# A change to a kernel

A Trainium2 kernel in raw Bass. Each change is traced through the code before it is run; then its result is given, and at the end why.

## The inputs

From the reference program:

~~~python
D_MODEL = 1024
BATCH = 1
SEQ = 256
DEPTH = 1
N_BRANCH = 4
BRANCH_WIDTH = 512
RWKV_HEADS = 8
RWKV_HEAD_DIM = BRANCH_WIDTH // RWKV_HEADS
RWKV_DECAY_RANK = 64
RWKV_ICL_RANK = 64
RWKV_VALUE_RANK = 32
RWKV_GATE_RANK = 128
RWKV_LNX_EPS = 64e-5
HGRN_HEADS = 4
HGRN_HEAD_DIM = BRANCH_WIDTH // HGRN_HEADS
MLSTM_HEADS = 4
MLSTM_HEAD_DIM = BRANCH_WIDTH // MLSTM_HEADS
CHUNK = 64
LRU_BLOCKS = 8
LRU_BLOCK_DIM = BRANCH_WIDTH // LRU_BLOCKS
LRU_C = 8.0
CONV_WIDTH = 4
N_EXPERTS = 32
TOP_K = 4
D_EXPERT = 1024
SWIGLU_LIMIT = 7.0
SWIGLU_ALPHA = 1.702
EXPERT_BLOCK = 128
D_PLE = 256
LN_EPS = 1e-5
NORM_EPS = 1e-6
DEEPNORM_ALPHA = (2 * DEPTH) ** 0.25
DEEPNORM_BETA = (8 * DEPTH) ** -0.25
RWKV_SPLITS = (BRANCH_WIDTH, BRANCH_WIDTH, BRANCH_WIDTH, RWKV_DECAY_RANK, RWKV_ICL_RANK, RWKV_GATE_RANK)
RWKV_COLS = 3 * BRANCH_WIDTH + RWKV_DECAY_RANK + RWKV_ICL_RANK + RWKV_GATE_RANK
HGRN_COLS = 4 * BRANCH_WIDTH
MLSTM_COLS = 4 * BRANCH_WIDTH + 2 * MLSTM_HEADS
def setup_inputs(seed=0):
    out = dict(first_inputs(seed))
    for name, value in second_inputs(seed + 1).items():
        if name != "x":
            out[name + "_2"] = value
    return out
def setup_inputs(seed=0):
    import zlib
    import numpy as np
    out = dict(_drawn_inputs(seed))
    spreads = {}
    factors = {'rwkv_w2': 2.7,
     'rwkv_lnx_b': 3.67,
     'mlstm_conv_b': 3.399,
     'mlstm_i_bias': 200.0,
     'lru_bx': 7.214,
     'lru_ba': 8.0,
     'expert_b_gu': 4.614,
     'expert_b_down': 3.439,
     'ev_a_q_norm_2': 8.0,
     'ev_a_k_norm_2': 8.0,
     'od_c_q_norm_2': 8.0,
     'od_c_k_norm_2': 8.0,
     'od_c_sinks_2': 8.0,
     'od_d_scale_2': 3.005}
    for name, (base, spread) in spreads.items():
        noise = np.random.default_rng([zlib.crc32(name.encode()), seed]).standard_normal(out[name].shape)
        drawn = base * np.exp(spread * noise) if base else spread * noise
        out[name] = jnp.asarray(drawn.astype(out[name].dtype))
    for name, factor in factors.items():
        out[name] = (out[name] * factor).astype(out[name].dtype)
    return out
~~~

## The kernel

This version passes the check below. Parts that the changes do not touch are left out, as marked.

~~~python
from contextlib import ExitStack
import numpy as np
import concourse.bass as bass
from concourse import mybir
F32 = mybir.dt.float32
ALU = mybir.AluOpType
ACT = mybir.ActivationFunctionType
AX = mybir.AxisListType
P = 128
T1 = 256
META = 16
T2 = T1 + META
# ... lines 13 to 17 left out
CHUNK_TILES = 32
# ... lines 19 to 22 left out
RC = 16
# ... lines 24 to 92 left out
N_COLS = _n
def constants():
    i = np.arange(P)
    c = {}
    c["eye"] = np.eye(P)
    c["ones"] = np.ones((P, P))
# ... lines 99 to 105 stand in the diff
            rot[h + 32 + d, h + d] = -1.0
            rot[h + d, h + 32 + d] = 1.0
    c["rot"] = rot
    t = np.arange(T1)
# ... lines 110 to 120 stand in the diff
        levels.append((i[:, None] // b == i[None] // b) * (i[:, None] % b < half) * (i[None] % b >= half) * 1.0)
    c["hgrn_levels"] = np.concatenate(levels, 1)
    c["mlstm_mask"] = np.concatenate([np.where((i[:, None] + s) <= t[None], 0.0, NEG) for s in (0, P)], 1)
    c["row_select"] = np.concatenate([(i == h)[:, None] * np.ones((1, P)) for h in range(4)], 1)
    tok = np.arange(T2)
    ck = (tok + 48) // 64
    qi = [np.minimum(q0 + i, T2 - 1) for q0, _ in Q3]
    c["dsa_mask"] = np.concatenate([np.where(ck[None] <= ck[q][:, None], 0.0, NEG) for q in qi], 1)
    c["swa_mask"] = np.concatenate([
        np.where((tok[None] < META) | ((ck[None] >= 1) & (ck[None] <= ck[q][:, None]) & (ck[None] >= ck[q][:, None] - 2)),
                 0.0, NEG) for q in qi], 1)
    c["ret_mask"] = np.concatenate([(q[:, None] <= tok[None]) * 1.0 for q in qi], 1)
    inv = 1.0 / (10000.0 ** (np.arange(0, 64, 2, dtype=np.float32) / np.float32(64)))
    ang = tok.astype(np.float32)[None] * inv.astype(np.float32)[i % 32][:, None]
    c["cos"], c["sin"] = np.cos(ang), np.sin(ang)
    lg = np.log(1.0 - 2.0 ** (-5.0 - np.arange(8)))
    hd = 2 * np.arange(4)[None] + (i // 64)[:, None]
    c["ret_q"] = np.exp(tok[None, None] * lg[hd][:, :, None]).reshape(P, -1)
    c["ret_k"] = (np.exp(-tok[None, None] * lg[hd][:, :, None]) * 64 ** -0.5).reshape(P, -1)
    c["pool_inv"] = np.concatenate([every / np.minimum(tok + 1, w) for w in (2, 4, 8, 16)], 1)
# ... lines 141 to 147 stand in the diff
              "odd": ["swa_mask", "pool_inv"]}
class Signal:
    def __init__(self, sem, count=0):
        self.sem, self.posts, self.takes, self.turn, self.turn_post = sem, count, count, None, None
        self.start = count
    def reader(self):
        return Signal(self.sem, self.start)
    def post(self):
        self.posts += 1
        return self.sem, 1
    def take(self, n=1):
        self.takes += n
        return self.sem, self._value(self.takes, self.turn)
    def posted(self):
        return self.sem, self._value(self.posts, self.turn_post)
# ... lines 163 to 165 left out
    def begin(self, i, per, posts=False):
        if posts:
            self.turn_post, self._p0 = (i, per), self.posts
        else:
            self.turn, self._t0 = (i, per), self.takes
    def end(self, times, posts=False):
        if posts:
            per, self.turn_post = self.turn_post[1], None
            assert self.posts - self._p0 == per, (self.sem, "posts", self.posts - self._p0, per)
            self.posts = self._p0 + per * times
        else:
            per, self.turn = self.turn[1], None
            assert self.takes - self._t0 == per, (self.sem, "takes", self.takes - self._t0, per)
            self.takes = self._t0 + per * times
# ... lines 180 to 182 left out
    for q, (posts, takes) in zip(signals, saved):
        q.posts, q.takes = posts, takes
class Weights:
    def __init__(self, ring, loaded, used):
        self.ring, self.loaded, self.used, self.at, self.pending, self.turn = ring, loaded, used, 0, None, None
    def take(self, pe, n=1):
        chunk, place = divmod(self.at, CHUNK_TILES)
        slot = chunk % SLOTS
        assert place + n <= CHUNK_TILES
        if place == 0:
            uses = chunk // SLOTS + 1
            if self.turn is not None:
                uses = self.turn[0] * self.turn[1] + uses
            pe.wait_ge(self.loaded[slot], uses * 16)
            assert self.pending is None
            if chunk:
                self.pending = (chunk - 1) % SLOTS
        self.at += n
        return self.ring[:, slot, place * P:(place + n) * P]
class Kernel:
    pass
def new_signal(K, name):
    sem, count = K.spare.pop() if K.spare else (K.new_semaphore(name), 0)
    K.counts.append(Signal(sem, count))
    return K.counts[-1]
def recycle(K):
    K.spare += [(s.sem, s.posts) for s in K.counts if s.takes in (s.start, s.posts)]
    K.counts = []
def matmul(K, out, lhsT, rhs, start, stop, signal=None):
    ins = K.nc.tensor.matmul(out, lhsT, rhs, start=start, stop=stop)
    if signal is not None:
        ins.then_inc(*signal.post())
    elif K.weights.pending is not None:
        ins.then_inc(K.weights.used[K.weights.pending], 1)
        K.weights.pending = None
    return ins
def stream_linear(K, pe, n_out, x, k_tiles, tokens, ready, free, banks=(0, 1, 2, 3)):
# ... lines 220 to 233 left out
def flat(ap):
    return ap.rearrange("p a t -> p (a t)")
def linker(eng, chain):
    def then(ins):
        ins.then_inc(*chain.post())
        eng.wait_ge(*chain.posted())
    return then
class Norm:
    def __init__(self, K, st, name, x, out, lhsT, count, eps, mean=True, whole=False, banks=(4, 5)):
        self.K, self.x, self.out, self.lhsT, self.count, self.eps, self.mean, self.whole = \
# ... lines 244 to 254 left out
    def _parts(self):
        if self.whole:
            return [(self.banks[0], 0, self.t)]
        per = 512 // self.t
# ... lines 259 to 278 left out
    def dve(self, dve, chain, last):
        K, c = self.K, 1.0 / self.count
        if self.mean:
            dve.drain().then_inc(*self.given.post())
            if self.whole:
                dve.wait_ge(*self.summed.take())
                dve.tensor_scalar(self.rstd[:, :], K.bank[self.banks[0]][:, 0:self.t], c, None, ALU.mult).then_inc(*chain.post())
                dve.wait_ge(*chain.posted())
                mean = self.rstd[:, :].rearrange("p (a t) -> p a t", a=1).to_broadcast([P, self.n, self.t])
                dve.tensor_tensor(out=self.out, in0=self.x, in1=mean, op=ALU.subtract).then_inc(*chain.post())
            else:
                parts = self._parts()
                dve.wait_ge(*self.summed.take(len(parts)))
                for b, i, m in parts:
                    dve.scalar_tensor_tensor(out=flat(self.out[:, i:i + m, :]), in0=K.bank[b][:, 0:m * self.t], scalar=-c,
                                             in1=flat(self.x[:, i:i + m, :]), op0=ALU.mult, op1=ALU.add).then_inc(*chain.post())
            dve.wait_ge(*chain.posted())
            src = self.out
        else:
            src = self.x
        dve.tensor_tensor(out=self.sq[:, :, :], in0=src, in1=src, op=ALU.mult).then_inc(*self.given.post())
        parts = self._parts()
        dve.wait_ge(*self.summed.take(len(parts)))
        for b, i, m in parts:
# ... lines 303 to 305 left out
            ins.then_inc(*(self.var if (b, i, m) == parts[-1] else chain).post())
        dve.wait_ge(*self.root.take())
        dve.reciprocal(self.rstd[:, :], self.rstd[:, :]).then_inc(*chain.post())
        dve.wait_ge(*chain.posted())
# ... lines 310 to 312 left out
        dve.tensor_tensor(out=self.out, in0=src, in1=r, op=ALU.mult).then_inc(*last.post())
# ... lines 314 to 338 left out
def load(K, pairs):
    @K.block.gpsimd
    def _(pool):
        for dst, src in pairs:
            pool.dma_start(dst, src).then_inc(K.small_loaded, 16)
    K.small_loads += len(pairs)
def log_sigmoid(K, st, name, x, out):
# ... lines 346 to 350 left out
    def act_log(act, chain):
        act.wait_ge(*abs_ready.take())
        act.activation(a[:, :], a[:, :], ACT.Exp, scale=-1.0).then_inc(*chain.post())
        act.wait_ge(*chain.posted())
# ... lines 355 to 360 left out
def rwkv_branch(K):
    nc, block, bank, col = K.nc, K.block, K.bank, K.col
    T = T1
    y = K.y_branch[:, 0]
    with ExitStack() as st:
        def sb(name, shape):
            return st.enter_context(nc.sbuf_tensor("rwkv_" + name, shape, F32))
        con = load_constants(K, st, "rwkv")
        w2a2, g2 = sb("w2a2", [P, W]), sb("g2", [P, W])
        load(K, [(w2a2[:, :], K.dram["rwkv_w2a2"]), (g2[:, :], K.dram["rwkv_g2"])])
# ... lines 371 to 378 stand in the diff
        with ExitStack() as middle:
            tw, sg, av, lw, kk, nrm, en = (middle.enter_context(nc.sbuf_tensor("rwkv_" + n, shape, F32)) for n, shape in (
                ("tanh_w", [64, T]), ("sig_g", [P, T]), ("a", [P, 4, T]), ("log_w", [P, 4, T]), ("kk", [P, 4, T]),
                ("kk_norm", [P, 4, T]), ("exp_neg", [P, 4, T])))
        bonus = sq
        r, k, v = zs[:, 0:4, :], zs[:, 4:8, :], zs[:, 8:12, :]
        z_ready, z_free, _ = new_signal(K, "rw_z_ready"), new_signal(K, "rw_z_free"), None
        z_sb = z_free.reader()
# ... lines 387 to 391 left out
        link, alink, gates_in_dve = new_signal(K, "rw_dve_chain"), new_signal(K, "rw_act_chain"), new_signal(K, "rw_low_rank_shifted")
        @block.tensor
        def _(pe):
# ... lines 395 to 408 left out
            for q in range(2):
                matmul(K, bank[q][:, :], K.con["ones_pair"][:, :], flat(sq[:, 2 * q:2 * q + 2, :]), True, True, ss_ready)
# ... lines 411 to 414 left out
        def _(act):
            for j in range(14):
                act.wait_ge(*z_ready.take())
                act.activation(z[:, j, 1:T + 1], bank[j % 4][:, 0:T], ACT.Copy).then_inc(*z_free.post())
# ... lines 419 to 421 left out
            for j in range(12):
# ... lines 423 to 428 left out
                else:
                    act.activation(g[:, q, :], bank[j % 4][:, 0:T], ACT.Copy).then_inc(*lora_free.post())
            act.drain().then_inc(*lora_out.post())
            act.wait_ge(*sums_ready.take())
            act.activation(flat(en[:, :, :]), flat(lsum[:, :, :]), ACT.Exp, scale=-1.0).then_inc(*alink.post())
            act.wait_ge(*alink.posted())
            act.activation(flat(ew[:, :, :]), flat(lsum[:, :, :]), ACT.Exp).then_inc(*alink.post())
            act.activation(flat(lprev[:, :, :]), flat(lprev[:, :, :]), ACT.Exp).then_inc(*exps_ready.post())
            act.wait_ge(*ss_ready.take(2))
            for q in range(2):
                act.activation(flat(nrm[:, 2 * q:2 * q + 2, :]), bank[q][:, :], ACT.Sqrt).then_inc(*(nrm_ready if q else alink).post())
        @block.vector
        def _(dve):
# ... lines 442 to 445 left out
            for j in range(14):
# ... lines 447 to 456 left out
                dve.wait_ge(*(link if j < 12 else shifted if j == 12 else gates_in_dve).posted())
            dve.wait_ge(*lora_out.take())
            then(dve.tensor_scalar(flat(lw[:, :, :]), flat(lw[:, :, :]), -float(np.exp(-0.5)), None, ALU.mult))
            for q in range(4):
                ins = dve.tensor_tensor_scan(out=lsum[:, q, :], data0=con["restart_rwkv"][:, :], data1=lw[:, q, :],
                                             initial=0.0, op0=ALU.mult, op1=ALU.add)
                then(ins)
            dve.tensor_tensor(out=lprev[:, :, :], in0=lsum[:, :, :], in1=lw[:, :, :], op=ALU.subtract).then_inc(*sums_ready.post())
            for q in range(4):
                then(dve.tensor_scalar(kk[:, q, :], k[:, q, :], col("rwkv_k_k", q), None, ALU.mult))
# ... lines 467 to 472 stand in the diff
            then(dve.reciprocal(nrm[:, :, :], nrm[:, :, :]))
            then(dve.tensor_tensor(out=nrm[:, :, :], in0=kk[:, :, :], in1=nrm[:, :, :], op=ALU.mult))
            dve.wait_ge(*exps_ready.take())
            then(dve.scalar_tensor_tensor(out=at[:, :, :], in0=nrm[:, :, :], scalar=-1.0, in1=lprev[:, :, :], op0=ALU.mult, op1=ALU.mult))
            then(dve.tensor_tensor(out=bt[:, :, :], in0=nrm[:, :, :], in1=av[:, :, :], op=ALU.mult))
            then(dve.tensor_tensor(out=bt[:, :, :], in0=bt[:, :, :], in1=en[:, :, :], op=ALU.mult))
            then(dve.tensor_tensor(out=rt[:, :, :], in0=r, in1=ew[:, :, :], op=ALU.mult))
            then(dve.tensor_tensor(out=kk[:, :, :], in0=r, in1=kt[:, :, :], op=ALU.mult))
            for q in range(4):
                ins = dve.tensor_scalar(kk[:, q, :], kk[:, q, :], col("rwkv_r_k", q), None, ALU.mult)
                if q < 3:
                    then(ins)
                else:
                    ins.then_inc(*rk_ready.post())
            then(dve.tensor_tensor(out=kt[:, :, :], in0=kt[:, :, :], in1=en[:, :, :], op=ALU.mult))
# ... lines 488 to 494 stand in the diff
        def _(pe):
            ln.pe(pe)
        @block.scalar
        def _(act):
            ln.act(act)
        @block.vector
        def _(dve):
            then = linker(dve, link)
            ln.dve(dve, link, normed)
            dve.wait_ge(*normed.posted())
            for q in range(4):
                then(dve.tensor_scalar(y[:, q, :], y[:, q, :], col("rwkv_lnx_g", q), col("rwkv_lnx_b", q), ALU.mult, ALU.add))
# ... lines 507 to 647 stand in the diff
    y = K.y_branch[:, 1]
    with ExitStack() as st:
        def sb(name, shape):
            return st.enter_context(nc.sbuf_tensor("hgrn_" + name, shape, F32))
        con = load_constants(K, st, "hgrn")
# ... lines 653 to 665 left out
        link, alink = new_signal(K, "hg_dve_chain"), new_signal(K, "hg_act_chain")
        dve_abs, act_log, dve_log = log_sigmoid(K, st, "hg", flat(f[:, :, :]), flat(lf[:, :, :]))
        rms = Norm(K, st, "hg", y, y, K.con["ones"][:, :], P, 1e-6, mean=False)
        @block.tensor
        def _(pe):
            stream_linear(K, pe, 12, lambda kt: K.x[:, kt, 0:T], DT, T, z_ready, z_free)
            stream_tokens(K, pe, lambda kt: K.x[:, kt, :], [(0, P), (P, P)], 4, v_ready, v_free, (4, 5))
            for level in range(9):
                pe.wait_ge(*level_ready.take())
                if level < 8:
                    for h in range(4):
                        for b in range(2):
                            at = h * T + b * P
# ... lines 679 to 695 left out
        def _(act):
            for j in range(12):
                act.wait_ge(*z_ready.take())
                dst, fn = [(q, ACT.Silu), (f, ACT.Copy), (g, ACT.Silu)][j // 4]
                act.activation(dst[:, j % 4, :], bank[j % 4][:, 0:T], fn).then_inc(*z_free.post())
            for b in range(2):
                act.wait_ge(*v_ready.take())
                act.activation(v[:, b, :], bank[4 + b][:, :], ACT.Copy).then_inc(*v_free.post())
            act.wait_ge(*z_free.posted())
            act.activation(flat(k[:, :, :]), flat(f[:, :, :]), ACT.Sigmoid, scale=-1.0).then_inc(*inputs.post())
            act_log(act, alink)
            for level in range(1, 9):
                act.wait_ge(*diffs.take())
                half, size = 2 ** level // 2, 2 ** level
# ... lines 710 to 714 left out
        def add_level(dve, then, level):
            dve.wait_ge(*level_done.take())
            mask = con["hgrn_levels"][:, level * P:(level + 1) * P].rearrange("p (a t) -> p a t", a=1).to_broadcast([P, 4, P]) if level < 8 else None
            for b in range(2):
                src = bank[b + 2 * (level % 2)][:, :].rearrange("p (a t) -> p a t", t=P)
# ... lines 720 to 727 left out
        def _(dve):
# ... lines 729 to 735 left out
            dve.wait_ge(*cum.posted())
# ... lines 737 to 740 left out
            for level in range(9):
                half, size = 2 ** level // 2, 2 ** level
# ... lines 743 to 745 left out
                else:
                    def halves(x):
# ... lines 748 to 751 left out
                    dve.tensor_tensor(out=halves(ek[:, :])[0], in0=middle, in1=left, op=ALU.subtract).then_inc(*diffs.post())
# ... lines 753 to 763 left out
            dve.wait_ge(*normed.posted())
# ... lines 765 to 774 left out
def mlstm_branch(K):
    nc, block, bank, col = K.nc, K.block, K.bank, K.col
    T = T1
    y = K.y_branch[:, 2]
    with ExitStack() as st:
        def sb(name, shape):
            return st.enter_context(nc.sbuf_tensor("mlstm_" + name, shape, F32))
        con = load_constants(K, st, "mlstm")
# ... lines 783 to 790 left out
        rows = sb("rows", [4, 2, T])
# ... lines 792 to 799 left out
        rows_ready, minus_m, em, bc_ready, bc_done = (new_signal(K, "ml_" + n) for n in ("rows_ready", "m", "exp_m", "rows_everywhere", "rows_copied"))
        arg_ready, w_ready, s_ready, s_done, h_ready, h_done, normed = \
            (new_signal(K, "ml_" + n) for n in ("arg", "weights", "products", "scores", "sums", "sums_read", "normed"))
        link, alink, fdone = new_signal(K, "ml_dve_chain"), new_signal(K, "ml_act_chain"), new_signal(K, "ml_log_f")
# ... lines 804 to 806 left out
        def _(pe):
# ... lines 808 to 814 left out
            pe.wait_ge(*rows_ready.take())
            for b in range(2):
                nc.tensor.transpose(bank[0][:, 4 * b:4 * b + 4], gs[:, b * P:(b + 1) * P], K.con["eye"][0:4, 0:4])
# ... lines 818 to 837 left out
        def _(act):
            for j in range(12):
                act.wait_ge(*z_ready.take())
                if j < 8:
                    act.activation(z[:, j, 3:T + 3], bank[j % 4][:, 0:T], ACT.Copy).then_inc(*z_free.post())
                else:
                    act.activation(o[:, j - 8, :], bank[j % 4][:, 0:T], ACT.Sigmoid).then_inc(*z_free.post())
            for b in range(2):
                act.wait_ge(*v_ready.take())
                act.activation(v[:, b, :], bank[4 + b][:, :], ACT.Copy).then_inc(*v_free.post())
# ... lines 848 to 854 left out
            act.activation(rows[:, 1, :], rows[:, 1, :], ACT.Exp).then_inc(*em.post())
            act.wait_ge(*convolved.take())
            act.activation(flat(qk[:, :, :]), flat(qk[:, :, :]), ACT.Silu).then_inc(*alink.post())
            act.wait_ge(*alink.posted())
            act.activation(flat(qk[:, 4:8, :]), flat(qk[:, 4:8, :]), ACT.Copy, scale=P ** -0.5).then_inc(*qk_ready.post())
# ... lines 860 to 866 left out
        def _(dve):
# ... lines 868 to 874 left out
            dve.wait_ge(*fdone.posted())
# ... lines 876 to 880 left out
            dve.tensor_tensor(out=rows[:, 1, :], in0=rows[:, 0, :], in1=fc[:, :], op=ALU.subtract).then_inc(*minus_m.post())
            dve.wait_ge(*em.take())
            dve.drain().then_inc(*rows_ready.post())
# ... lines 884 to 908 left out
            dve.wait_ge(*normed.posted())
# ... lines 910 to 913 left out
def lru_branch(K):
    nc, block, bank, col = K.nc, K.block, K.bank, K.col
    T = T1
    y = K.y_branch[:, 3]
    with ExitStack() as st:
        def sb(name, shape):
            return st.enter_context(nc.sbuf_tensor("lru_" + name, shape, F32))
# ... lines 921 to 930 left out
        link, alink, ldone = new_signal(K, "lr_dve_chain"), new_signal(K, "lr_act_chain"), new_signal(K, "lr_lambda")
# ... lines 932 to 944 left out
        def _(act):
            act_log(act, alink)
            for j in range(8):
                act.wait_ge(*z_ready.take())
                if j < 4:
                    act.activation(z[:, j, 3:T + 3], bank[j % 4][:, 0:T], ACT.Copy).then_inc(*z_free.post())
# ... lines 951 to 990 left out
def merge(K):
    nc, block, bank, col = K.nc, K.block, K.bank, K.col
    T = T1
    with ExitStack() as st:
        def sb(name, shape):
            return st.enter_context(nc.sbuf_tensor("merge_" + name, shape, F32))
        gate, prod = sb("gate", [P, 2, T]), sb("product", [P, 2, T])
# ... lines 998 to 1000 left out
        link = new_signal(K, "mg_dve_chain")
# ... lines 1002 to 1031 left out
        def _(dve):
            then = linker(dve, link)
            for i in range(4 * DT):
# ... lines 1035 to 1037 left out
                dst = merged[:, d, :] if n == 0 else prod[:, i % 2, :]
# ... lines 1039 to 1057 left out
def router_and_ple(K):
    nc, block, bank = K.nc, K.block, K.bank
    T = T1
    with ExitStack() as st:
        def sb(name, shape):
            return st.enter_context(nc.sbuf_tensor("router_" + name, shape, F32))
# ... lines 1064 to 1070 left out
        lg_ready, shifted, exps, gates_rows, turned, gates_ready = \
            (new_signal(K, "rt_" + n) for n in ("logits", "top", "exps", "gates", "turned", "gates_in_place"))
        chosen, placed, rows_ready, rows_done = (new_signal(K, "rt_" + n) for n in ("chosen", "places", "token_rows", "rows_copied"))
        con = load_constants(K, st, "router")
# ... lines 1075 to 1077 left out
        link = new_signal(K, "rt_dve_chain")
# ... lines 1079 to 1091 left out
                        ins = nc.tensor.transpose(bank[4 + half][:, k * P:(k + 1) * P], K.x[:, 4 * half + k, b * P:(b + 1) * P], K.con["eye"][:, :])
# ... lines 1093 to 1095 left out
            nc.tensor.matmul(bank[6][:, 0:NE], con["before"][:, :], K.chosen[:, 0, 0:NE], start=True, stop=True)
            nc.tensor.matmul(bank[6][:, NE:2 * NE], K.con["ones"][:, :], K.chosen[:, 0, 0:NE], start=True, stop=False)
            nc.tensor.matmul(bank[6][:, NE:2 * NE], con["before"][:, :], K.chosen[:, 1, 0:NE], start=False, stop=True)
# ... lines 1099 to 1103 left out
                ins = nc.tensor.transpose(bank[4][0:NE, b * P:(b + 1) * P], K.gates_rows[:, b, 0:NE], K.con["eye"][:, :])
# ... lines 1105 to 1162 left out
def experts(K):
    nc, block, bank = K.nc, K.block, K.bank
    T, S, HW = T1, SLOTS_SMALL, D // 2
    with ExitStack() as st:
        def sb(name, shape):
            return st.enter_context(nc.sbuf_tensor("expert_" + name, shape, F32))
        con = load_constants(K, st, "experts")
# ... lines 1170 to 1176 left out
        gate, sg, h = sb("gate_part", [P, 4, HW]), sb("sigmoid", [P, 4, HW]), sb("hidden", [P, 4, HW])
# ... lines 1178 to 1184 left out
        rows = (slice(0, S), slice(S, 2 * S))
        def both(eng, i, signals, body):
            tokens = eng.value_load(K.load_of[0:1, bass.ds(i, 1)], min_val=0, max_val=T)
            saved, at, pending = counters(signals), K.weights.at, K.weights.pending
# ... lines 1189 to 1218 left out
        def _(pe):
            eye = K.con["eye"][:, :]
# ... lines 1221 to 1270 left out
            posted = [gathered, xt_ready, gate_ready, up_ready, ht_ready, y_ready, out_ready]
# ... lines 1272 to 1329 left out
                dve.tensor_copy(sel[:, :], K.con["eye"][0:NE, e].to_broadcast([NE, P])).then_inc(*sel_ready.post())
# ... lines 1331 to 1397 left out
def second_norm(K):
    nc, block, bank, col = K.nc, K.block, K.bank, K.col
    with ExitStack() as st:
        ln = Norm(K, st, "l2", K.acc[:, :, :], K.acc[:, :, :], K.con["ones"][:, :], D, 1e-5, whole=True)
        link, normed = new_signal(K, "l2_dve_chain"), new_signal(K, "l2_normed")
        load(K, [(K.x[:, :, 0:META], K.dram["meta"])])
        loads = 16 * K.small_loads
        turned = new_signal(K, "l2_turned")
# ... lines 1406 to 1432 left out
    normed, hn_ready, link = new_signal(K, name + "_normed"), new_signal(K, name + "_hn"), new_signal(K, name + "_dve_chain")
# ... lines 1434 to 1443 left out
def swiglu(K, gain, layer):
    nc, block, bank = K.nc, K.block, K.bank
    T = T2
    name = f"{gain[:4]}_{layer}"
    with ExitStack() as st:
        def sb(n, shape):
            return st.enter_context(nc.sbuf_tensor(name + n, shape, F32))
# ... lines 1451 to 1488 left out
    def __init__(self, K, st, name, q, k, v, mask, out, sink=None):
        self.K, self.q, self.k, self.v, self.mask, self.out, self.sink = K, q, k, v, mask, out, sink
        sb = lambda n, s: st.enter_context(K.nc.sbuf_tensor(name + n, s, F32))
# ... lines 1492 to 1494 left out
        self.s_ready, self.max_ready, self.e_ready, self.p_ready, self.t_ready, self.pt_ready, self.o_ready, self.o_free, self.chain, self.ac = \
# ... lines 1496 to 1500 left out
        K, nc, bank = self.K, self.K.nc, self.K.bank
# ... lines 1502 to 1511 left out
                ins = nc.tensor.transpose(bank[2 + n % 2][0:kn, kt * P:kt * P + qn], self.p[0:qn, n % 2, k0:k0 + kn], K.con["eye"][0:qn, 0:qn])
# ... lines 1513 to 1523 left out
        K, bank = self.K, self.K.bank
# ... lines 1525 to 1539 left out
        K, bank = self.K, self.K.bank
        then = linker(dve, self.chain)
# ... lines 1542 to 1560 left out
def even_mixer(K):
    nc, block, bank, col = K.nc, K.block, K.bank, K.col
    T = T2
    with ExitStack() as outer:
        def sb(st, name, shape):
            return st.enter_context(nc.sbuf_tensor("even_" + name, shape, F32))
# ... lines 1567 to 1570 left out
        with ExitStack() as st:
# ... lines 1572 to 1616 left out
            def _(act):
                scalar(act)
                for j in range(29):
                    dst = aqk[:, j, :] if j < 8 else iq[:, j - 8, :] if j < 13 else bq[:, j - 13, :] if j < 21 else bg[:, j - 21, :]
                    act.wait_ge(*z_ready.take())
                    act.activation(dst, bank[j % 4][:, 0:T], ACT.Silu if j >= 21 else ACT.Copy).then_inc(*z_free.post())
                for half in range(3):
                    for b, (t0, tn) in enumerate(Q3):
                        act.wait_ge(*v_ready.take())
                        dst = av[0:tn, b, :] if half == 0 else bv[0:tn, b, (half - 1) * 512:half * 512]
# ... lines 1627 to 1632 left out
            def _(dve):
# ... lines 1634 to 1642 left out
                for qt, (q0, qn) in enumerate(Q3):
                    s = score[0:qn, qt, :]
                    for h in range(8):
                        dve.wait_ge(*ix_ready.take())
                        dst = s if h == 0 else r[0:qn, h % 2, :]
# ... lines 1648 to 1654 left out
                    src = s
                    for _ in range(TOPK2 // 8):
                        then(dve.max(top[0:qn, :], src))
                        then(dve.match_replace(work[0:qn, :], in_to_replace=top[0:qn, :], in_values=src, imm_value=-3e38))
                        src = work[0:qn, :]
# ... lines 1660 to 1674 left out
def retention(K, outer, bqk, bg, bv, y):
    nc, block, bank = K.nc, K.block, K.bank
    T = T2
    with ExitStack() as st:
        def sb(name, shape):
            return st.enter_context(nc.sbuf_tensor("ret_" + name, shape, F32))
        con = load_constants(K, st, "ret")
# ... lines 1682 to 1684 left out
        r_ready, r_free, rotated, s_ready, s_sb, o_ready, o_free, link, normed = \
# ... lines 1686 to 1748 left out
    block, bank = K.block, K.bank
# ... lines 1750 to 1759 left out
def odd_mixer(K):
    nc, block, bank, col = K.nc, K.block, K.bank, K.col
    T = T2
    with ExitStack() as st:
        def sb(name, shape):
            return st.enter_context(nc.sbuf_tensor("odd_" + name, shape, F32))
        con = load_constants(K, st, "odd")
# ... lines 1767 to 1776 left out
        z_ready, z_free, v_ready, v_free, link = (new_signal(K, "od_" + n) for n in ("z_ready", "z_free", "v_ready", "v_free", "chain"))
# ... lines 1778 to 1813 left out
        def _(dve):
# ... lines 1815 to 1830 left out
            for j in range(4):
                src = dx[:, j, :]
                for step in range(j + 1):
                    dst = (s0, s1)[step % 2]
                    sh = 2 ** step
                    then(dve.tensor_tensor(out=dst[:, PAD:PAD + T], in0=src[:, PAD:PAD + T], in1=src[:, PAD - sh:PAD + T - sh], op=ALU.add))
                    src = dst[:, :]
# ... lines 1838 to 1854 left out
def build(nc, upto=len(STAGES)):
    K = Kernel()
    K.nc = nc
# ... lines 1858 to 1862 left out
    K.dram = {n: dram("in_" + n, s) for n, s in SMALL.items()}
    K.const_dram = {n: dram("const_" + n, v.shape) for n, v in constants().items()}
    out = dram("out_t", (P, DT, T1), "ExternalOutput")
    with ExitStack() as ctx:
        def sb(name, shape):
            return ctx.enter_context(nc.sbuf_tensor(name, shape, F32))
        sem = lambda name: ctx.enter_context(nc.semaphore(name))
        K.new_semaphore, K.spare, K.counts = sem, [], []
        K.bank = [ctx.enter_context(nc.psum_tensor(f"bank{i}", [P, 512], F32)) for i in range(8)]
        ring = sb("weight_ring", [P, SLOTS, CHUNK_TILES * P])
        K.x = sb("x", [P, DT, T2])
        K.cols = sb("columns_sb", [P, N_COLS])
        K.col = lambda name, j: K.cols[:, COL_AT[name] + j:COL_AT[name] + j + 1]
        loaded = [sem(f"weights_loaded{i}") for i in range(SLOTS)]
        used = [sem(f"weights_used{i}") for i in range(SLOTS)]
        K.weights = Weights(ring, loaded, used)
        K.small_loaded, K.small_loads = sem("small_loaded"), 0
        K.x_loaded, K.cols_loaded, K.stage_done, stored = sem("x_loaded"), sem("cols_loaded"), sem("stage_done"), sem("stored")
        K.stages = 0
        K.block = ctx.enter_context(nc.Block())
# ... lines 1883 to 1893 left out
        K.con = {c: sb("c_" + c, [P, K.const_dram[c].shape[1]]) for c in CONST_SETS["all"]}
# ... lines 1895 to 1899 left out
        with ExitStack() as moe:
            K.gates = moe.enter_context(nc.sbuf_tensor("gates", [NE, T1], F32))
            K.chosen, K.gates_rows, K.place = (moe.enter_context(nc.sbuf_tensor(n, [P, 2, NE + 1], F32)) for n in ("chosen", "gate_rows", "place"))
# ... lines 1903 to 1917 left out
def layout(inputs):
    a = {k: np.asarray(v) for k, v in inputs.items()}
    kt = lambda w: w.reshape(-1, P, w.shape[-1]).transpose(1, 0, 2)
    ev = a["ev_w_in_2"][0]
    od = a["od_w_in_2"][0]
    src = {"ev_ik": np.concatenate([ev[:, 2048:2112]] * 2, 1),
           "od_ck": np.concatenate([od[:, 512:576]] * 2 + [od[:, 576:640]] * 2, 1)}
    stream = np.empty((N_CHUNKS, P, CHUNK_TILES, P), np.float32)
    at = 0
# ... lines 1927 to 1972 left out
~~~

## The check

Each version is built for the chip and then run in the instruction-level simulator with its race detector on. The run must end, and the outputs must be finite and agree with the reference within bounds. A version can fail by a data race, a semaphore race, a deadlock, NaN or inf, wrong values, a read of memory that it has not written, or a refusal by the build. The simulator fills memory that was never written with NaN and refuses most reads of bytes that still belong to an earlier tile.

## Change 1, to the kernel above

~~~diff
--- before.py
+++ after.py
@@ -99,7 +99,6 @@
     c["before"] = (i[:, None] < i[None]) * 1.0
     c["slots"] = np.ones((P, 1)) * np.arange(SLOTS_SMALL)
     c["ones_pair"] = (i[:, None] // 64 == i[None] // 64) * 1.0
-    c["stacked_eye"] = np.vstack([np.eye(64), np.eye(64)])
     rot = np.zeros((P, P))
     for h in (0, 64):
         for d in range(32):
@@ -110,11 +109,12 @@
     every = np.ones((P, 1))
     c["restart_rwkv"] = every * (t % RC != 0)
     c["restart_row"] = every * (t != 0)
-    head, tm = i // RC, i % RC
-    same = head[:, None] == head[None]
-    c["rwkv_strict"] = same * (tm[:, None] < tm[None]) * 1.0
-    c["rwkv_upto"] = same * (tm[:, None] <= tm[None]) * 1.0
-    c["rwkv_below"] = same * (tm[:, None] > tm[None]) * 1.0
+    pair, tm, col_pair, col_tm = i // RC % 4, i % RC, i[:64] // RC, i[:64] % RC
+    same = pair[:, None] == col_pair[None]
+    strict, upto = same & (tm[:, None] < col_tm[None]), same & (tm[:, None] <= col_tm[None])
+    c["rwkv_before"] = np.concatenate([strict, upto], 1) * 1.0
+    c["rwkv_after"] = (same & (tm[:, None] > col_tm[None])) * 1.0
+    c["rwkv_pair"] = np.repeat(pair[:, None] == np.arange(4)[None], 64, 1) * 1.0
     levels = [np.eye(P)]
     for l in range(1, 8):
         b, half = 2 ** l, 2 ** (l - 1)
@@ -141,7 +141,7 @@
     return {k: np.ascontiguousarray(v, dtype=np.float32) for k, v in c.items()}
 CONST_SETS = {"all": ["eye", "ones", "ones_pair"],
               "router": ["before"], "experts": ["slots"],
-              "rwkv": ["restart_rwkv", "stacked_eye", "rwkv_strict", "rwkv_upto", "rwkv_below"],
+              "rwkv": ["restart_rwkv", "rwkv_before", "rwkv_after", "rwkv_pair"],
               "hgrn": ["restart_row", "hgrn_levels"],
               "mlstm": ["mlstm_mask", "row_select"],
               "even": ["dsa_mask"], "ret": ["ret_mask", "rot", "cos", "sin", "ret_q", "ret_k"],
@@ -371,8 +371,9 @@
         loads = 16 * K.small_loads
         zs = sb("shifted", [P, 14, T])
         g, lsum, lprev, sq = (sb(n, [P, 4, T]) for n in ("g", "log_sum", "log_prev", "kk_sq"))
-        bt, kt, rt = (sb(n, [P, 4, T]) for n in ("b_t", "k_t", "r_t"))
-        at, ew = lprev, lsum
+        ew = lsum
+        ops = sb("chunk_inputs", [P, 5, 4, T])
+        at, rt, bt, kt = (ops[:, n] for n in range(4))
         with ExitStack() as early:
             z = early.enter_context(nc.sbuf_tensor("rwkv_z", [P, 14, T + 1], F32))
             diff = early.enter_context(nc.sbuf_tensor("rwkv_diff", [P, T], F32))
@@ -467,6 +468,7 @@
             dve.tensor_tensor(out=sq[:, :, :], in0=kk[:, :, :], in1=kk[:, :, :], op=ALU.mult).then_inc(*sq_ready.post())
             for q in range(4):
                 then(dve.tensor_scalar(kt[:, q, :], av[:, q, :], -1.0, col("rwkv_k_a", q), ALU.add, ALU.mult))
+            then(dve.tensor_copy(ops[:, 4], v))
             then(dve.scalar_tensor_tensor(out=kt[:, :, :], in0=kt[:, :, :], scalar=1.0, in1=k, op0=ALU.add, op1=ALU.mult))
             dve.wait_ge(*nrm_ready.take())
             then(dve.tensor_scalar(nrm[:, :, :], nrm[:, :, :], 1e-12, None, ALU.max))
@@ -488,7 +490,7 @@
             dve.wait_ge(*bonus_ready.take(2))
             for q in range(2):
                 then(dve.tensor_tensor(out=flat(bonus[:, 2 * q:2 * q + 2, :]), in0=bank[q][:, :], in1=flat(v[:, 2 * q:2 * q + 2, :]), op=ALU.mult))
-        rwkv_chunks(K, st, con, at, bt, kt, rt, v, ew, y, link)
+        rwkv_chunks(K, st, con, ops, ew, y)
         ln = Norm(K, st, "rw", y, y, K.con["ones_pair"][:, :], 64, 64e-5)
         normed = new_signal(K, "rw_normed")
         @block.tensor
@@ -507,141 +509,135 @@
             then(dve.tensor_tensor(out=y, in0=y, in1=bonus[:, :, :], op=ALU.add))
             then(dve.tensor_tensor(out=y, in0=y, in1=g[:, :, :], op=ALU.mult))
     end_stage(K)
-def rwkv_chunks(K, st, con, at, bt, kt, rt, v, ew, y, link):
+def rwkv_chunks(K, st, con, ops, ew, y):
     nc, block, bank = K.nc, K.block, K.bank
-    NCH = T1 // RC
-    H = 4 * 160
+    NCH, R = T1 // RC, 64
     def sb(name, shape):
         return st.enter_context(nc.sbuf_tensor("rwkv_" + name, shape, F32))
-    xar, xb, xk, xv = sb("ar_x", [P, 2, H]), sb("b_x", [P, H]), sb("k_x", [P, H]), sb("v_x", [P, H])
+    cur = sb("chunk", [P, 5, R])
+    xar = sb("ar_by_pair", [P, 2, 4 * (R + RC)])
     state = sb("state", [P, 4, 64])
-    mt_b, mt_k, m_b = sb("mt_b", [P, 2, P]), sb("mt_k", [P, 2, P]), sb("m_b", [P, P])
-    v_rows, b_rows, k_rows = sb("v_rows", [P, 64]), sb("b_rows", [P, 4, P]), sb("k_rows", [P, 4, P])
-    m2, m2t, m4, m4t, m8t = (sb(n, [P, P]) for n in ("m2", "m2t", "m4", "m4t", "m8t"))
-    u = sb("u", [P, 64])
-    ydup = sb("y_twice", [P, 2, 64])
-    to_pe, to_dve, to_act, act_out = (new_signal(K, "rwc_" + n) for n in ("for_tensor", "for_vector", "for_scalar", "rows_copied"))
-    chain, y_twice, y_turned = new_signal(K, "rwc_dve_chain"), new_signal(K, "rwc_y_twice"), new_signal(K, "rwc_y_turned")
-    def tile(x, p):
-        return x[:, p * P:(p + 1) * P]
+    mt_b, mt_k, m_b = sb("mt_b", [P, 2, R]), sb("mt_k", [P, 2, R]), sb("m_b", [P, R])
+    rows_vbk = sb("rows_vbk", [P, 3, 64])
+    v_by, u_by = sb("v_by_pair", [P, 4, 64]), sb("u_by_pair", [P, 4, 64])
+    m2, m2t, m4, m4t, m8t = (sb(n, [P, R]) for n in ("m2", "m2t", "m4", "m4t", "m8t"))
+    u, y_rows = sb("u", [P, 64]), sb("y_rows", [P, 64])
+    to_pe, to_dve, rows_ready, rows_sb, y_sb, y_turned, y_done, chain = (
+        new_signal(K, "rwc_" + n) for n in ("for_tensor", "for_vector", "rows_ready", "rows_sb", "y_rows", "y_turned", "y_done", "chain"))
+    rows_too = rows_sb.reader()
+    halves = (slice(0, 64), slice(64, P))
+    eye = K.con["eye"]
+    def product(out, lhsT, rhs, start=True, stop=True):
+        for h in halves:
+            ins = nc.tensor.matmul(out(h), lhsT(h), rhs(h), start=start, stop=stop)
+        return ins
     @block.tensor
     def _(pe):
         with pe.Fori(0, NCH) as i:
             to_pe.begin(i, 7)
-            act_out.begin(i, 1)
-            y_twice.begin(i, 1)
+            rows_sb.begin(i, 1)
+            y_sb.begin(i, 1)
             pe.wait_ge(*to_pe.take())
-            for p in range(4):
-                ax = xar[:, :, p * P:(p + 1) * P]
-                nc.tensor.matmul(bank[0][:, 0:256].rearrange("p (a n) -> p a n", a=2), tile(xb, p), ax, start=p == 0, stop=p == 3)
-            for p in range(4):
-                ax = xar[:, :, p * P:(p + 1) * P]
-                nc.tensor.matmul(bank[1][:, 0:256].rearrange("p (a n) -> p a n", a=2), tile(xk, p), ax, start=p == 0, stop=p == 3)
-            for p in range(4):
-                ins = nc.tensor.matmul(bank[2][:, 0:P], xar[:, 0, p * P:(p + 1) * P], tile(xb, p), start=p == 0, stop=p == 3)
-            ins.then_inc(*to_dve.post())
-            for p in range(4):
-                nc.tensor.matmul(bank[3][:, 0:64], tile(xv, p), con["stacked_eye"][:, :], start=p == 0, stop=p == 3)
-            for p in range(4):
-                nc.tensor.transpose(bank[4][:, p * P:(p + 1) * P], tile(xb, p), K.con["eye"][:, :])
-            for p in range(4):
-                ins = nc.tensor.transpose(bank[5][:, p * P:(p + 1) * P], tile(xk, p), K.con["eye"][:, :])
-            ins.then_inc(*to_act.post())
-            for p in range(4):
-                nc.tensor.matmul(bank[6][:, 0:64], xar[:, 0, p * P:(p + 1) * P], state[:, p, :], start=p == 0, stop=False)
+            ar = lambda h: cur[h, 0:2, :].rearrange("p a n -> p (a n)")
+            product(lambda h: bank[0][h, 0:2 * R], lambda h: cur[h, 2, :], ar)
+            product(lambda h: bank[1][h, 0:2 * R], lambda h: cur[h, 3, :], ar)
+            product(lambda h: bank[2][h, 0:R], lambda h: cur[h, 0, :], lambda h: cur[h, 2, :]).then_inc(*to_dve.post())
+            for n, x in enumerate((4, 2, 3)):
+                ins = product(lambda h: bank[3][h, n * 64:(n + 1) * 64], lambda h: cur[h, x, :], lambda h: eye[h, h])
+            ins.then_inc(*rows_ready.post())
+            for a in range(2):
+                for p in range(4):
+                    product(lambda h: bank[6 + a][h, 0:64], lambda h: xar[h, a, p * R:(p + 1) * R], lambda h: state[h, p, :], p == 0, False)
             pe.wait_ge(*to_pe.take())
-            pe.wait_ge(*act_out.take())
-            nc.tensor.matmul(bank[6][:, 0:64], mt_k[:, 0, :], v_rows[:, :], start=False, stop=True)
-            nc.tensor.matmul(bank[0][:, 0:P], mt_b[:, 0, :], m_b[:, :], start=True, stop=True)
-            nc.tensor.matmul(bank[1][:, 0:P], m_b[:, :], mt_b[:, 0, :], start=True, stop=True).then_inc(*to_dve.post())
+            pe.wait_ge(*rows_sb.take())
+            v = lambda h: rows_vbk[h, 0, :]
+            product(lambda h: bank[6][h, 0:64], lambda h: mt_k[h, 0, :], v, False, True)
+            product(lambda h: bank[0][h, 0:R], lambda h: mt_b[h, 0, :], lambda h: m_b[h, :])
+            product(lambda h: bank[1][h, 0:R], lambda h: m_b[h, :], lambda h: mt_b[h, 0, :]).then_inc(*to_dve.post())
+            product(lambda h: bank[7][h, 0:64], lambda h: mt_k[h, 1, :], v, False, False)
             pe.wait_ge(*to_pe.take())
-            nc.tensor.matmul(bank[6][:, 64:128], mt_b[:, 0, :], u[:, :], start=True, stop=True)
-            nc.tensor.matmul(bank[2][:, 0:P], m2t[:, :], m2[:, :], start=True, stop=True)
-            nc.tensor.matmul(bank[3][:, 0:P], m2[:, :], m2t[:, :], start=True, stop=True).then_inc(*to_dve.post())
+            product(lambda h: bank[6][h, 0:64], lambda h: mt_b[h, 0, :], lambda h: u[h, :])
+            product(lambda h: bank[2][h, 0:R], lambda h: m2t[h, :], lambda h: m2[h, :])
+            product(lambda h: bank[3][h, 0:R], lambda h: m2[h, :], lambda h: m2t[h, :]).then_inc(*to_dve.post())
             pe.wait_ge(*to_pe.take())
-            nc.tensor.matmul(bank[6][:, 128:192], m2t[:, :], u[:, :], start=True, stop=True)
-            nc.tensor.matmul(bank[0][:, 0:P], m4[:, :], m4t[:, :], start=True, stop=True).then_inc(*to_dve.post())
+            product(lambda h: bank[6][h, 0:64], lambda h: m2t[h, :], lambda h: u[h, :])
+            product(lambda h: bank[0][h, 0:R], lambda h: m4[h, :], lambda h: m4t[h, :]).then_inc(*to_dve.post())
+            growth = lambda h: bank[5][h, 0:256]
+            by = lambda x: lambda h: x[h, :, :].rearrange("p a v -> p (a v)")
+            product(growth, lambda h: rows_vbk[h, 2, :], by(v_by), True, False)
             pe.wait_ge(*to_pe.take())
-            nc.tensor.matmul(bank[6][:, 192:256], m4t[:, :], u[:, :], start=True, stop=True).then_inc(*to_dve.post())
+            product(lambda h: bank[6][h, 0:64], lambda h: m4t[h, :], lambda h: u[h, :]).then_inc(*to_dve.post())
             pe.wait_ge(*to_pe.take())
-            nc.tensor.matmul(bank[6][:, 256:320], m8t[:, :], u[:, :], start=True, stop=True).then_inc(*to_dve.post())
+            product(lambda h: bank[6][h, 0:64], lambda h: m8t[h, :], lambda h: u[h, :]).then_inc(*to_dve.post())
             pe.wait_ge(*to_pe.take())
-            for p in range(4):
-                nc.tensor.matmul(bank[7][:, 0:64], xar[:, 1, p * P:(p + 1) * P], state[:, p, :], start=p == 0, stop=False)
-            nc.tensor.matmul(bank[7][:, 0:64], mt_b[:, 1, :], u[:, :], start=False, stop=False)
-            nc.tensor.matmul(bank[7][:, 0:64], mt_k[:, 1, :], v_rows[:, :], start=False, stop=True)
-            for p in range(4):
-                nc.tensor.matmul(bank[1][:, p * 64:(p + 1) * 64], b_rows[:, p, :], u[:, :], start=True, stop=False)
-                ins = nc.tensor.matmul(bank[1][:, p * 64:(p + 1) * 64], k_rows[:, p, :], v_rows[:, :], start=False, stop=True)
-            ins.then_inc(*to_dve.post())
-            pe.wait_ge(*y_twice.take())
-            nc.tensor.matmul(bank[2][:, 0:P], ydup[:, :, :].rearrange("p a v -> p (a v)"), K.con["eye"][:, :], start=True, stop=True)\
-                .then_inc(*y_turned.post())
-            to_pe.end(NCH)
-            act_out.end(NCH)
-            y_twice.end(NCH)
+            product(growth, lambda h: rows_vbk[h, 1, :], by(u_by), False, True).then_inc(*to_dve.post())
+            product(lambda h: bank[7][h, 0:64], lambda h: mt_b[h, 1, :], lambda h: u[h, :], False, True).then_inc(*y_turned.post())
+            pe.wait_ge(*y_sb.take())
+            product(lambda h: bank[4][h, 0:64], lambda h: y_rows[h, :], lambda h: eye[h, h]).then_inc(*y_turned.post())
+            for q in (to_pe, rows_sb, y_sb):
+                q.end(NCH)
     @block.scalar
     def _(act):
         with act.Fori(0, NCH) as i:
-            to_act.begin(i, 1)
-            act.wait_ge(*to_act.take())
-            nc.scalar.activation(v_rows[:, :], bank[3][:, 0:64], ACT.Copy)
-            nc.scalar.activation(flat(b_rows[:, :, :]), bank[4][:, :], ACT.Copy)
-            nc.scalar.activation(flat(k_rows[:, :, :]), bank[5][:, :], ACT.Copy).then_inc(*act_out.post())
-            to_act.end(NCH)
+            rows_ready.begin(i, 1)
+            y_turned.begin(i, 2)
+            act.wait_ge(*rows_ready.take())
+            act.activation(rows_vbk[:, :, :].rearrange("p a v -> p (a v)"), bank[3][:, 0:192], ACT.Copy).then_inc(*rows_sb.post())
+            act.wait_ge(*y_turned.take())
+            act.activation(y_rows[:, :], bank[7][:, 0:64], ACT.Copy).then_inc(*y_sb.post())
+            act.wait_ge(*y_turned.take())
+            act.activation(y[:, :, bass.ds(i * RC, RC)], bank[4][:, 0:64].rearrange("p (a t) -> p a t", a=4), ACT.Copy)\
+               .then_inc(*y_done.post())
+            rows_ready.end(NCH)
+            y_turned.end(NCH)
     @block.vector
     def _(dve):
         then = linker(dve, chain)
-        for t in (xar, xb, xk, xv, state):
-            then(dve.memset(t[...], 0.0))
-        per = 3
+        then(dve.memset(xar[:, :, :], 0.0))
+        then(dve.memset(state[:, :, :], 0.0))
+        pair = con["rwkv_pair"][:, :].rearrange("p (a v) -> p a v", a=4)
+        def by_pair(x):
+            return x.rearrange("p (a v) -> p a v", a=1).to_broadcast([P, 4, 64])
         with dve.Fori(0, NCH) as i:
             to_dve.begin(i, 7)
-            y_turned.begin(i, 1)
-            chain.begin(i, per, posts=True)
+            rows_too.begin(i, 1)
+            chain.begin(i, 2, posts=True)
             now = bass.ds(i * RC, RC)
-            for half in (0, 1):
-                rows = slice(64 * half, 64 * half + 64)
-                for dst, src in ((xar[rows, 0, :], at), (xar[rows, 1, :], rt), (xb[rows, :], bt), (xk[rows, :], kt), (xv[rows, :], v)):
-                    own = dst.rearrange("q (p s) -> q p s", s=160)[:, :, half * RC:half * RC + RC]
-                    ins = dve.tensor_copy(own, src[rows, :, now])
-            ins.then_inc(*to_pe.post())
+            for a in range(2):
+                own = xar[:, a, :].rearrange("p (a n) -> p a n", a=4)[:, :, 0:RC]
+                dve.tensor_copy(own, ops[:, a, :, now])
+            dve.tensor_copy(cur[:, :, :].rearrange("p n (q t) -> p (n q) t", t=RC),
+                            ops[:, :, :, now].rearrange("p n q t -> p (n q) t")).then_inc(*to_pe.post())
             dve.wait_ge(*to_dve.take())
-            dve.tensor_tensor(out=mt_b[:, 0, :], in0=bank[0][:, 0:P], in1=con["rwkv_strict"][:, :], op=ALU.mult)
-            dve.tensor_tensor(out=mt_b[:, 1, :], in0=bank[0][:, P:2 * P], in1=con["rwkv_upto"][:, :], op=ALU.mult)
-            dve.tensor_tensor(out=mt_k[:, 0, :], in0=bank[1][:, 0:P], in1=con["rwkv_strict"][:, :], op=ALU.mult)
-            dve.tensor_tensor(out=mt_k[:, 1, :], in0=bank[1][:, P:2 * P], in1=con["rwkv_upto"][:, :], op=ALU.mult)
-            dve.tensor_tensor(out=m_b[:, :], in0=bank[2][:, 0:P], in1=con["rwkv_below"][:, :], op=ALU.mult).then_inc(*to_pe.post())
+            dve.tensor_tensor(out=flat(mt_b[:, :, :]), in0=bank[0][:, 0:2 * R], in1=con["rwkv_before"][:, :], op=ALU.mult)
+            dve.tensor_tensor(out=flat(mt_k[:, :, :]), in0=bank[1][:, 0:2 * R], in1=con["rwkv_before"][:, :], op=ALU.mult)
+            dve.tensor_tensor(out=m_b[:, :], in0=bank[2][:, 0:R], in1=con["rwkv_after"][:, :], op=ALU.mult).then_inc(*to_pe.post())
+            dve.wait_ge(*rows_too.take())
+            dve.tensor_tensor(out=v_by[:, :, :], in0=by_pair(rows_vbk[:, 0, :]), in1=pair, op=ALU.mult)
             dve.wait_ge(*to_dve.take())
             dve.tensor_copy(u[:, :], bank[6][:, 0:64])
-            dve.tensor_copy(m2[:, :], bank[0][:, 0:P])
-            dve.tensor_copy(m2t[:, :], bank[1][:, 0:P]).then_inc(*to_pe.post())
+            dve.tensor_copy(m2[:, :], bank[0][:, 0:R])
+            dve.tensor_copy(m2t[:, :], bank[1][:, 0:R]).then_inc(*to_pe.post())
             dve.wait_ge(*to_dve.take())
-            dve.tensor_tensor(out=u[:, :], in0=u[:, :], in1=bank[6][:, 64:128], op=ALU.add)
-            dve.tensor_copy(m4[:, :], bank[2][:, 0:P])
-            dve.tensor_copy(m4t[:, :], bank[3][:, 0:P]).then_inc(*to_pe.post())
+            dve.tensor_tensor(out=u[:, :], in0=u[:, :], in1=bank[6][:, 0:64], op=ALU.add)
+            dve.tensor_copy(m4[:, :], bank[2][:, 0:R])
+            dve.tensor_copy(m4t[:, :], bank[3][:, 0:R]).then_inc(*to_pe.post())
             dve.wait_ge(*to_dve.take())
-            dve.tensor_tensor(out=u[:, :], in0=u[:, :], in1=bank[6][:, 128:192], op=ALU.add)
-            dve.tensor_copy(m8t[:, :], bank[0][:, 0:P]).then_inc(*to_pe.post())
+            dve.tensor_tensor(out=u[:, :], in0=u[:, :], in1=bank[6][:, 0:64], op=ALU.add)
+            dve.tensor_copy(m8t[:, :], bank[0][:, 0:R]).then_inc(*to_pe.post())
             dve.wait_ge(*to_dve.take())
-            dve.tensor_tensor(out=u[:, :], in0=u[:, :], in1=bank[6][:, 192:256], op=ALU.add).then_inc(*to_pe.post())
+            dve.tensor_tensor(out=u[:, :], in0=u[:, :], in1=bank[6][:, 0:64], op=ALU.add).then_inc(*to_pe.post())
             dve.wait_ge(*to_dve.take())
-            dve.tensor_tensor(out=u[:, :], in0=u[:, :], in1=bank[6][:, 256:320], op=ALU.add).then_inc(*to_pe.post())
+            then(dve.tensor_tensor(out=u[:, :], in0=u[:, :], in1=bank[6][:, 0:64], op=ALU.add))
+            dve.tensor_tensor(out=u_by[:, :, :], in0=by_pair(u[:, :]), in1=pair, op=ALU.mult).then_inc(*to_pe.post())
             dve.wait_ge(*to_dve.take())
-            dve.tensor_copy(ydup[:, 0, :], bank[7][:, 0:64])
-            dve.tensor_copy(ydup[:, 1, :], bank[7][:, 0:64]).then_inc(*y_twice.post())
-            then(dve.tensor_tensor(out=flat(state[:, :, :]), in0=flat(state[:, :, :]), in1=bank[1][:, 0:256], op=ALU.add))
+            then(dve.tensor_tensor(out=flat(state[:, :, :]), in0=flat(state[:, :, :]), in1=bank[5][:, 0:256], op=ALU.add))
             decay = ew[:, :, bass.ds(i * RC + RC - 1, 1)].to_broadcast([P, 4, 64])
-            then(dve.tensor_tensor(out=state[:, :, :], in0=state[:, :, :], in1=decay, op=ALU.mult))
-            dve.wait_ge(*y_turned.take())
-            turned = bank[2][:, 0:P].rearrange("q (p a t) -> q p a t", a=2, t=RC)
-            for half in (0, 1):
-                rows = slice(64 * half, 64 * half + 64)
-                ins = dve.tensor_copy(y[rows, :, now], turned[rows, :, half, :])
-            then(ins)
+            dve.tensor_tensor(out=state[:, :, :], in0=state[:, :, :], in1=decay, op=ALU.mult)
             to_dve.end(NCH)
-            y_turned.end(NCH)
+            rows_too.end(NCH)
             chain.end(NCH, posts=True)
+        dve.wait_ge(y_done.sem, y_done.posts - 1 + NCH)
 def hgrn_branch(K):
     nc, block, bank, col = K.nc, K.block, K.bank, K.col
     T = T1
~~~

### Trace

1. The hunks in order.
 - Constants: `stacked_eye` and three 128-wide masks go. `rwkv_before` [128,128], `rwkv_after` [128,64] and `rwkv_pair` [128,256] come, and `CONST_SETS` follows.
 - Buffers: `at, rt, bt, kt` become views of `ops` [P,5,4,T]. `at` no longer aliases `lprev`.
 - Vector: a copy of `v` into `ops[:, 4]`.
 - Call: `rwkv_chunks(K, st, con, ops, ew, y)`.
 - `rwkv_chunks`: rewritten with half-array products, banks 0-7, and new signals `rows_ready, rows_sb, y_sb, y_turned, y_done`. The y write moves to the scalar engine.

2. Do the constants have the right shape? `same` is [128,64], with row pair `i // 16 % 4` against column pair. `np.repeat(..., 64, 1)` puts pair q at columns 64q..64q+63, which matches `"p (a v) -> p a v", a=4`. No printed reader of `stacked_eye` remains.

3. Does every `ops` slot have a writer before the loop? `at`, `bt`, `rt` and `kt` are written through `then`, and slot 4 by `then(dve.tensor_copy(ops[:, 4], v))`, after the shift lines wait on `posted()`. Slots 0..3 are a, r, b, k; the products use 0:2 as a,r, 2 as b, 3 as k and 4 as v. That agrees.

4. Space. `ops` costs 20480 bytes where `bt, kt, rt` cost 12288. Chunk buffers shrink by more than 13 KB, constants stay level, and the `middle` buffers share that region. The peak changes by less than about 2 KB; the total cannot be formed from the printed lines.

5. Indices. Pair p of `xar` sits at column 80p; block p is columns 64p..64p+63, so its data is at offset 16p, as the row order requires. The rest stays 0 from the memset. At i=0 `now` is 0:16, at i=7 112:128, at i=15 240:256. Both sides of the `cur` copy are [P,20,16].

6. Mathematics. `m_b` = L and `mt_b[:,0]` = L^T. Bank 0 gives L·L (`m2`), bank 1 its transpose, banks 2 and 3 give `m4` and `m4t`, and bank 0 again gives `m8t`. Then u is multiplied by (1+L), (1+L2), (1+L4), (1+L8). Bank 5 sums k·v_by and b·u_by per pair. Bank 4 is y transposed to dims by (pair, t). All consistent.

7. Loop counts. Vector posts to `to_pe`: cur, m_b, m2t, m4t, m8t, u, u_by, which is 7. PE takes 7. PE posts to `to_dve`: bank 2, bank 1, bank 3, bank 0, two u products, growth, which is 7; vector takes 7. `chain` has two `then` calls, against `chain.begin(i, 2, posts=True)`. `y_turned` is posted twice and taken twice. `rows_sb` is posted once and taken separately by PE and by `rows_too`. No cycle appears: each first post precedes its take.

8. PSUM. Can PE overwrite bank 3 under the scalar read? The second bank 3 product follows `pe.wait_ge(*rows_sb.take())` and a later vector post. Bank 7 is next written after `y_sb` has been taken; bank 4 only after the next `y_sb`, which the in-order scalar engine posts behind its bank 4 read. Bank 6 is rewritten only after the post that follows its read. While vector reads 6, 0, 1, PE writes 7; while it reads 6 and 0, PE writes 5; while it reads 5, PE writes 7 and 4. Different banks throughout. The two halves write different quadrants, and the Trainium skill's PSUM page gives clearing per bank and quadrant, so one half's start leaves the other half's bits alone.

9. SBUF reuse. `mt_b[:,1]` and `u` are read by the bank 7 product after the last `to_dve` post. Vector rewrites `mt_b` only after the next trip's first `to_dve` post, which is later in PE order. `rows_vbk` is read by vector before post 3, and PE's next `rows_ready` lies behind that. `v_by` is written before post 3 and read after take 4. The added `then` separates u from `u_by`.

10. y after the loop. The scalar engine posts `y_done` once per trip, so a semaphore starting at s reaches s+16. `dve.wait_ge(y_done.sem, y_done.posts - 1 + NCH)` waits for s+1-1+16 = s+16. Norm's `given` follows, so PE and vector see y complete and bank 4 free.

11. What is recorded for `y_done`? `post()` is traced once inside the loop, so `posts` is s+1. No `begin(..., posts=True)`/`end` scales it, and no `take()` is called, so `takes` equals `start`. `recycle` runs `K.spare += [(s.sem, s.posts) for s in K.counts if s.takes in (s.start, s.posts)]`. The test holds, and the semaphore enters the spare list as s+1 while its true value is s+16.

12. Do the other loop signals escape? `to_pe`: takes s+112, posts s+7, excluded. `rows_ready`, `rows_sb`, `y_sb`: takes s+16, posts s+1, excluded. `y_turned`: s+32 against s+2, excluded. `chain`: takes = start, but posts scaled to s+2+32, which is true. In the removed code every single-post loop signal was taken and scaled, so all were excluded. `y_done` alone is kept with a wrong count.

13. Who gets it? `K.spare.pop()` takes from the end. After `y_done` in `K.counts` come `chain`, Norm's signals (four visible: given, summed, var, root) and `rw_normed`. About six pops later `y_done` comes out. `hgrn_branch` uses more than that many: z_ready, z_free, v_ready, v_free, inputs, level_ready, level_done, diffs, cum, link, alink and more. The call of `recycle` and hgrn's creation order are left out, so the exact receiver is not shown.

14. Consequence. The new signal believes s+1; its first wait asks s+2, already met by trip 2 of the rwkv loop. Waits up to s+16, the first fifteen, pass with no producer having run. For `level_ready` PE would read vector's operands unordered; for `v_ready` or `z_ready` the scalar engine would read a bank PE is writing. Nothing hangs, since waits only become too weak. The old increments are ordered before the stage, so the fault shows as unordered accesses; stale data or NaN would come behind them.

15. Weighing. The chunk loop itself holds up in numbers and ordering. The fault is the stale recycled count of `y_done`, met in the stage that reuses the semaphore, most likely hgrn. The forecast is a data race, with a semaphore race as the other reading; the remaining doubt is the unprinted call of `recycle`.

Verdict before the run: it fails with a data race (chance of passing: 15 in 100).

### Result

The version failed with a data race.

~~~text
RaceCondition: Single-core race (core 0)
READ(hgrn_decay_q) without proper synchronization with prior op WRITE(hgrn_decay_q) which is Activation instruction #100, but this READ is only synchronized with Activation instructions through #99.
Prior Instruction I-1023 : ACT Activation wait:S[rwc_chain]>=35 out=[dt.float32@hgrn_decay_q_set+1:[[1024, 128], [2, 512]]] in=[dt.float32@hgrn_decay_q_set+1:[[1024, 128], [2, 512]], 0, 1, 0] func=ActivationFunctionType.Exp  update:S[rw_sq]++1
Current Instruction I-1084 : DVE TensorTensor wait:S[rwc_y_done]>=2 out=[dt.float32@hgrn_q_level_set+1:[[1024, 128], [2, 512]]] in=[dt.float32@hgrn_q_set+1:[[1024, 128], [2, 512]], dt.float32@hgrn_decay_q_set+1:[[1024, 128], [2, 512]]] op=AluOpType.mult  update:S[rw_ss]++1
~~~

## Trying a fix

Steps 11 to 14 found it. The hgrn read of `hgrn_decay_q` waits only for `rwc_y_done>=2`, the stale 1 plus one, so ordering stops at Activation #99, before #100. The posts of `y_done` must be scaled over the loop, and the closing wait must use the scaled count.

~~~diff
--- before.py
+++ after.py
@@ -582,4 +582,5 @@
             rows_ready.begin(i, 1)
             y_turned.begin(i, 2)
+            y_done.begin(i, 1, posts=True)
             act.wait_ge(*rows_ready.take())
             act.activation(rows_vbk[:, :, :].rearrange("p a v -> p (a v)"), bank[3][:, 0:192], ACT.Copy).then_inc(*rows_sb.post())
@@ -591,4 +592,5 @@
             rows_ready.end(NCH)
             y_turned.end(NCH)
+            y_done.end(NCH, posts=True)
     @block.vector
     def _(dve):
@@ -638,5 +640,5 @@
             rows_too.end(NCH)
             chain.end(NCH, posts=True)
-        dve.wait_ge(y_done.sem, y_done.posts - 1 + NCH)
+        dve.wait_ge(*y_done.posted())
 def hgrn_branch(K):
     nc, block, bank, col = K.nc, K.block, K.bank, K.col
~~~

`end` sets `posts` to start plus 16, the true value, so `recycle` hands on a right count and the first hgrn wait needs a new increment. The assertion sees one post per trip. The vector block is traced after `end`, so `posted()` gives the same 16 as the old expression. No space or semaphore is added. The remaining risk is a later fault or a wrong value that the race hid. Chance of passing: 90 in 100.

The patched version passed the check.

The run confirms that the scaled count clears the race and that no later fault or wrong value was hidden behind it in the check; the patched version was not run on a chip. The patch cures the fault. The closing wait still asks for all 16 posts, so it gives up no overlap and no part of the change. Its three hunks were run only together. By the printed code they belong together: with the posts scaled, the old expression would have asked for 16 - 1 + 16 = 31, which 16 posts never reach.

## Why change 1 failed

The rule comes from the code: a semaphore's count on entering `K.spare` must equal its real value, since the next signal starts from it. In the removed `rwkv_chunks`, each loop signal was either scaled or kept out by the filter in `recycle`.

A chip would be harmed too. The Trainium skill's architecture page says engines synchronize only through semaphores, so the multiply could take values from before the `Exp`. That was not run on a chip.

The trace in hindsight. The forecast of a data race was right. Steps 11 and 12 decided it and hold: they single out `y_done`. Step 12's "s+2+32" for `chain` is borne out by the printed wait for 35, with s = 0.

Step 13 rested on left-out lines for the receiver, and the signals named in step 14 were examples. The result settles the open doubt: the semaphore reached hgrn, on the wait of the vector multiply that reads what the scalar engine's `Exp` writes. Step 4's peak of "about 2 KB" also rests on unprinted allocations. Step 1 lists `y_turned` among the new signals, but the removed code already had a signal of that name; nothing in the forecast rests on it.

To carry over. When a change adds a semaphore posted inside a hardware loop, check the count left in its bookkeeping as well as the waits on it, because a recycling pool hands the recorded count to a later stage.
